# A change to a kernel

A Trainium2 kernel in raw Bass. Each change is traced through the code before it is run; then its result is given, and at the end why.

## The inputs

From the reference program:

~~~python
D_MODEL = 1024
BATCH = 1
SEQ = 2048
DEPTH = 1
DEC_BATCH = 1
DEC_SEQ = 32
PAST_LEN = 1024
CHUNK = 64
D_MIX = 2 * D_MODEL
N_MIX_GROUPS = 4
D_GROUP = D_MIX // N_MIX_GROUPS
CONV_W = 4
LRU_BLOCK = 64
LRU_BLOCKS = D_GROUP // LRU_BLOCK
LRU_C = 8.0
RWKV_HEAD = 64
RWKV_HEADS = D_GROUP // RWKV_HEAD
RWKV_RANK_W = 64
RWKV_RANK_A = 64
RWKV_SHIFT_W = 3 * D_GROUP + RWKV_RANK_W + RWKV_RANK_A
RWKV_DECAY_SCALE = 0.6065306597126334
RWKV_LN_EPS = 64e-5
SSD_HEAD = 64
SSD_HEADS = D_GROUP // SSD_HEAD
SSD_STATE = 64
SSD_GROUPS = 2
SSD_CONV_CH = D_GROUP + 2 * SSD_GROUPS * SSD_STATE
HGRN_HEADS = 8
HGRN_DK = D_GROUP // HGRN_HEADS
HGRN_DV = D_GROUP // HGRN_HEADS
MEM_LEN = 256
MEM_HEADS = 4
MEM_HEAD_DIM = D_MODEL // MEM_HEADS
NORM_EPS = 1e-6
SPLITS = (D_GROUP, D_GROUP, RWKV_SHIFT_W, D_GROUP, SSD_CONV_CH, SSD_HEADS, D_GROUP, D_GROUP, D_GROUP, D_GROUP, D_GROUP)
D_IN_PROJ = 8 * D_GROUP + RWKV_SHIFT_W + SSD_CONV_CH + SSD_HEADS
~~~

The reference program's inputs, by name, type and shape:

~~~text
x_prompt: float32 [1, 2048, 1024]
x_sample: float32 [1, 32, 1024]
state_lru_conv: float32 [1, 1, 3, 512]
state_lru_h: float32 [1, 1, 512]
state_rwkv_shift: float32 [1, 1, 1664]
state_rwkv_wkv: float32 [1, 1, 8, 64, 64]
state_ssd_conv: float32 [1, 1, 3, 768]
state_ssd_h: float32 [1, 1, 8, 64, 64]
state_hgrn_s: float32 [1, 1, 8, 64, 64]
cache_mem_k: float32 [1, 1, 256, 4, 256]
cache_mem_v: float32 [1, 1, 256, 4, 256]
mem_prompt: float32 [1, 256, 1024]
g_pre: float32 [1, 1024]
g_post: float32 [1, 1024]
g_pre_x: float32 [1, 1024]
g_post_x: float32 [1, 1024]
w_in: float32 [1, 1024, 6536]
w_out: float32 [1, 2048, 1024]
lru_conv_w: float32 [1, 4, 512]
lru_conv_b: float32 [1, 512]
lru_w_r: float32 [1, 8, 64, 64]
lru_b_r: float32 [1, 512]
lru_w_i: float32 [1, 8, 64, 64]
lru_b_i: float32 [1, 512]
lru_lambda: float32 [1, 512]
rwkv_mu: float32 [1, 1664]
rwkv_w0: float32 [1, 512]
rwkv_w_up: float32 [1, 64, 512]
rwkv_a0: float32 [1, 512]
rwkv_a_up: float32 [1, 64, 512]
rwkv_k_k: float32 [1, 512]
rwkv_k_a: float32 [1, 512]
rwkv_r_k: float32 [1, 8, 64]
rwkv_ln_g: float32 [1, 512]
rwkv_ln_b: float32 [1, 512]
ssd_conv_w: float32 [1, 4, 768]
ssd_conv_b: float32 [1, 768]
ssd_dt_bias: float32 [1, 8]
ssd_a_log: float32 [1, 8]
ssd_d: float32 [1, 8]
ssd_norm_g: float32 [1, 512]
hgrn_lb_logits: float32 [1, 512]
hgrn_norm_g: float32 [1, 512]
mem_g: float32 [1, 1024]
mem_w_q: float32 [1, 1024, 1024]
mem_w_k: float32 [1, 1024, 1024]
mem_w_v: float32 [1, 1024, 1024]
mem_w_o: float32 [1, 1024, 1024]
~~~

## The kernel

This version passes the check below. Parts that the changes do not touch are left out, as marked.

~~~python
from contextlib import ExitStack
import concourse.bass as bass
from concourse import mybir
F32 = mybir.dt.float32
F32R = mybir.dt.float32r
ALU = mybir.AluOpType
ACT = mybir.ActivationFunctionType
AX_X = mybir.AxisListType.X
P = 128
BANK = 512
D_MODEL = 1024
D_GROUP = 512
CONV_W = 4
HALO = CONV_W - 1
HEADS = 8
HEAD = 64
PAIRS = HEADS // 2
SUB = 32
MEM_LEN = 256
MEM_HEADS = 4
MEM_HEAD_DIM = D_MODEL // MEM_HEADS
# ... lines 22 to 26 left out
NORM_EPS = 1e-6
RWKV_LN_EPS = 64e-5
KT = D_MODEL // P
YT = D_MIX // P
XA, GA, PB, GB, XBC, Z, QD, FD, ID, GD, N_CH_TILES = 0, 4, 8, 21, 25, 31, 35, 39, 43, 47, 51
HK2, HQ2, HQ, HK = XA, GA, QD, FD
RHAT, KAPPA, BNEG, KHAT, RK, RW_V, N_PC_TILES = PB, PB + 4, 51, 55, 59, 63, 67
# ... lines 34 to 37 left out
        self.sem, self.names, self.base, self.seen = sem, table.setdefault(key, []), 1, []
        self.index = {n: k + 1 for k, n in enumerate(self.names)}
# ... lines 40 to 42 left out
        self.base, self.seen = i * len(self.names) + 1, []
# ... lines 44 to 47 left out
    def at(self, name, ago=0):
# ... lines 49 to 53 left out
def load_ln_and_exp(nc, act):
    act.add_instruction(mybir.InstLoadActFuncSet(name=nc.get_next_instruction_name(), act_func_set_id=6,
                                                 engine=mybir.EngineType.Activation, ins=[], outs=[]))
def bc(ap, dim, n):
    v = ap.unsqueeze(dim)
    shape = list(v.shape)
    shape[dim] = n
    return v.broadcast_to(shape)
def next_place(nc):
    return -(-nc.sbuf_base // 32) * 32
def placed(nc, name, shape, dtype, at):
    return nc.alloc_sbuf_tensor_at(name, shape, dtype, offset=at)
# ... lines 66 to 76 left out
def project_pass(nc, x_prompt, x_sample, g_pre, w_in, a, pc, dts, yt, h_ends, r_ends, state_in, states_out, TP, TS):
# ... lines 78 to 80 left out
    NT = TP // P
    LEAD = 4
    M_LAST = TP - (GROUPS - 1) * N
    assert GROUPS * N == TALL and LEAD + N <= BANK and TS <= P and 0 < M_LAST < N
    units = [("dt", Z)]
# ... lines 86 to 100 left out
    EDGES, OUTS, THS = 23, 7, 2
# ... lines 102 to 110 left out
        kind, n = units[u]
        if kind in has_edges:
# ... lines 113 to 118 left out
        if kind in has_tanh:
# ... lines 120 to 122 left out
        made = [(name, u, g) for name in {"dt": (), "conv": (), "forget": (), "query": ("hq", "hq2")}.get(kind, ("out",))]
# ... lines 124 to 146 left out
    with ExitStack() as ctx:
        def sb(name, shape, dtype=F32):
            return ctx.enter_context(nc.sbuf_tensor(f"in_{name}", shape, dtype))
        used = []
        def sem(name):
            used.append(ctx.enter_context(nc.semaphore(f"in_{name}")))
            return used[-1]
        ctx.enter_context(nc.allow_non_contiguous_dma(reason="states and vectors over channels, once"))
# ... lines 155 to 159 left out
        XB = 3
        x_in = [placed(nc, f"in_x_in{j}", [P, D_MODEL], F32, full_at + (2 + j) * KB4) for j in range(XB)]
        assert 5 * KB4 <= 4 * (2 * TALL + 1000)
        rstd = sb("rstd", [P, XB])
        eps = sb("eps", [P, 1])
        one = sb("one", [P, 1])
        tiny = sb("tiny", [P, 1])
        ident = sb("ident", [P, P])
# ... lines 168 to 207 left out
        first = sb("first", [P, N + SUB])
# ... lines 209 to 218 left out
        ps = ctx.enter_context(nc.psum_tensor("in_ps", [P, 8, BANK], F32))
        const_in, link_s, const_made, vectors_in = sem("const_in"), sem("link"), sem("const_made"), sem("vectors_in")
# ... lines 221 to 223 left out
        normed_at, turned, normed = sem("normed_at"), sem("turned"), sem("normed")
# ... lines 225 to 229 left out
        stored = [sem(f"stored{j}") for j in range(OUTS)]
# ... lines 231 to 245 left out
        block = ctx.enter_context(nc.Block())
# ... lines 247 to 256 left out
        vectors = [(lru_b[:, 0, :], col(a["lru_b_r"])), (lru_b[:, 1, :], col(a["lru_b_i"])), (lam[:, :], col(a["lru_lambda"])),
                   (lru_h0[:, :], lru_h_of(state_in)),
                   (rw_b[:, 0, :], col(a["rwkv_w0"])), (rw_b[:, 1, :], col(a["rwkv_a0"])),
                   (rw_vec[:, 0, :], col(a["rwkv_k_k"])), (rw_vec[:, 1, :], col(a["rwkv_k_a"])),
                   (rw_vec[:, 3, :], col(a["rwkv_r_k"].rearrange("a h k -> a (h k)"))),
                   (dt_par[:, 0, :], a["ssd_dt_bias"].broadcast_to([P, HEADS])),
# ... lines 263 to 370 left out
            def link(ins):
                count[0] += 1
                ins.then_inc(link_s, 1)
                pool.wait_ge(link_s, count[0])
# ... lines 375 to 598 left out
        def _(vec):
            MUL, ADD, SUBTRACT = ALU.mult, ALU.add, ALU.subtract
# ... lines 601 to 635 left out
                def link(ins):
                    n_sp[0] += 1
                    ins.then_inc(sp_vec, 1)
                    vec.wait_ge(sp_vec, n_sp[0])
# ... lines 640 to 783 left out
                def link(ins):
                    n[0] += 1
                    ins.then_inc(dt_copied_parts, 1)
                    vec.wait_ge(dt_copied_parts, n[0])
# ... lines 788 to 1060 left out
    def sb(name, shape):
        return ctx.enter_context(nc.sbuf_tensor(f"{tag}_{name}", shape, F32))
    c = {
        "ident": sb("ident", [P, P]),
# ... lines 1065 to 1082 left out
def fill_masks(pool, link, c, L):
    half = [slice(0, 64), slice(64, 128)]
    link(pool.memset(c["ones"][:, :], 1.0 / 512))
    link(pool.memset(c["headones"][:, :], 0.0))
    link(pool.memset(c["headmean"][:, :], 0.0))
# ... lines 1088 to 1096 stand in the diff
    link(pool.memset(c["causal"][:, :, :], 1.0))
    link(pool.memset(c["subcausal"][:, :], 1.0))
# ... lines 1099 to 1106 left out
    for a in half:
        for k, base in ((0, -1), (1, 0)):
# ... lines 1109 to 1112 left out
        link(pool.affine_select(out=v, in_=v, compare_op=ALU.is_ge, fill=0.0, base=0,
                                pattern=[[1, L]], channel_multiplier=-1))
# ... lines 1115 to 1119 left out
        link(pool.affine_select(out=v, in_=v, compare_op=ALU.not_equal, fill=1.0, base=0,
                                pattern=[[-1, L]], channel_multiplier=1))
        for n in c["levels"]:
# ... lines 1123 to 1125 left out
            link(pool.affine_select(out=v, in_=v, compare_op=ALU.is_ge, fill=0.0, base=n - 1,
                                    pattern=[[2 * n, L // (2 * n)], [0, 2 * n]], channel_multiplier=-1))
        v = c["low1"][a, :].rearrange("p (b r) -> p b r", r=2)
        link(pool.affine_select(out=v, in_=v, compare_op=ALU.is_equal, fill=0.0, base=-1,
                                pattern=[[-2, L // 2], [0, 2]], channel_multiplier=1))
class MixerConstants:
    def __init__(self, nc, ctx, w, L, state_in):
        def sb(name, shape):
            return ctx.enter_context(nc.sbuf_tensor(f"mixc_{name}", shape, F32))
        self.L = L
        self.masks = make_masks(nc, ctx, L, "mixc")
        self.kvec = sb("kvec", [P, 3, 4])
        self.gains = sb("gains", [P, 2, 4])
        self.eps = sb("eps", [P, 3])
# ... lines 1140 to 1145 stand in the diff
        self.loads = [
            (self.kvec[:, 0, :], col(w["rwkv_ln_g"])), (self.kvec[:, 1, :], col(w["rwkv_ln_b"])),
            (self.gains[:, 0, :], col(w["ssd_norm_g"])), (self.gains[:, 1, :], col(w["hgrn_norm_g"])),
# ... lines 1149 to 1152 left out
        self.loads += state_views(state_in, self.hg_sample, self.turn)
    def load(self, sync):
        for dst, src in self.loads:
            sync.dma_start(dst, src).then_inc(self.loaded, 16)
# ... lines 1157 to 1162 stand in the diff
    halves = [slice(0, 64), slice(64, 128)]
    out = [(hg[:, :, :], s["hgrn_s"].rearrange("a b (q h) k v -> (h k) (a b q) v", h=2))]
    for h in range(2):
        wk = s["wkv"].rearrange("a b (q h) v k -> h v (a b q) k", h=2)
        out.append((turned[halves[h], 0, :, :], wk[h, :, :, :]))
# ... lines 1168 to 1174 stand in the diff
    halves = [slice(0, 64), slice(64, 128)]
    hrows = [slice(0, L), slice(64, 64 + L)]
    with ExitStack() as ctx:
        def sb(name, shape):
            return ctx.enter_context(nc.sbuf_tensor(f"{tag}_{name}", shape, F32))
        def sem(name):
            return ctx.enter_context(nc.semaphore(f"{tag}_{name}"))
        ctx.enter_context(nc.allow_non_contiguous_dma(reason="vectors over channels, one value per partition, once"))
        c, kvec, gains, eps = constants.masks, constants.kvec, constants.gains, constants.eps
        ps = ctx.enter_context(nc.psum_tensor(f"{tag}_ps", [P, 8, BANK], F32))
# ... lines 1185 to 1211 left out
        bv = by_channel("bv")
# ... lines 1213 to 1224 left out
        hv_tok, hk_key, hs_mid = (of_heads(n, HEAD) for n in ("hv_tok", "hk_key", "hs_mid"))
# ... lines 1226 to 1231 stand in the diff
        states_stored = sem("states_stored")
# ... lines 1233 to 1237 left out
        states_set, turn_pe = sem("states_set"), sem("turn_pe")
# ... lines 1239 to 1256 left out
        block = ctx.enter_context(nc.Block())
# ... lines 1258 to 1281 left out
        def _(sync):
# ... lines 1283 to 1289 left out
            def load(i, j, n):
                cols = bass.ds(i * TT, TT)
                of = lambda t, n: pc[t:t + n, :, cols].rearrange("t p m -> p t m")
                chunks = h_ends[:, :, bass.ds(i * NCH, NCH), :].rearrange("q p c b -> p q c b")
                parts = ((gate_io[j][:, 4:8, :], of(Z, 4)), (hg_in[j][:, 8:20, :], of(QD, 12)), (hg_in[j][:, 0:8, :], of(HK2, 8)),
                         (ends[j][:, :, :, :], chunks), (gate_io[j][:, 0:4, :], of(GB, 4)), (gate_io[j][:, 8:12, :], of(GD, 4)))
                one_by_one(parts, loaded[j], n * 16 * LOADS)
# ... lines 1297 to 1311 left out
            def one_by_one(parts, arrived, first):
                for d, (dst, src) in enumerate(parts):
                    if d:
                        sync.wait_ge(arrived, first + 16 * d)
                        settle()
                    sync.dma_start(dst, src).then_inc(arrived, 16)
            def settle():
                sync.sem_inc(waits_met, 1)
            def store(i, j):
# ... lines 1321 to 1324 left out
                sync.dma_start(yt[0][4:YT, :, bass.ds(i * TT, TT)].rearrange("t p m -> p t m"),
                               gate_io[j][:, :, :]).then_inc(stored, 16)
            def tile(n, j):
# ... lines 1328 to 1333 left out
                store(i, j)
# ... lines 1335 to 1344 stand in the diff
            i = PROMPT - NB
            at_tile(i)
            sync.wait_ge(padded, 7)
            sample_in()
# ... lines 1349 to 1354 stand in the diff
            store(i, i % NB)
            n_out = 0
            for k, (s, state, turned) in enumerate(zip(states_out, states, turns)):
                sync.wait_ge(turned_out, 2 * k + 2)
                for src, dst in state_views(s, state[2], turned):
                    n_out += 1
                    sync.dma_start(dst, src).then_inc(states_stored, 16)
            sync.wait_ge(states_stored, 16 * n_out)
            sync.wait_ge(stored, 16 * PROMPT)
            sync.wait_ge(lru_in, 16)
            sync.wait_ge(ahead_in, 16 * len(ahead))
        def chunk(ap, k):
# ... lines 1367 to 1372 stand in the diff
                pool.wait_ge(*steps.last())
# ... lines 1374 to 1422 left out
            g_f.start(pool)
# ... lines 1424 to 1431 stand in the diff
                act.activation(o, x, fn, scale=scale, **k).then_inc(*a_s.did(name))
# ... lines 1433 to 1450 left out
            def front_norm_ln():
                act.wait_ge(*pe_f.at("yc_ms"))
                f(rms[:, :], ps[:, 0, 0:TT], ACT.Ln, "yc_ln", bias=eps[:, 1:2])
            def front_norm_exp():
# ... lines 1455 to 1465 stand in the diff
                    for k in range(NCH):
                        act.wait_ge(*pe_s.at(f"tu{m}_{k}"))
                        for r in rows:
                            b(tu_inv[r, k, first:2, :, :].rearrange("p a q t -> p (a q t)"), ps[r, 1 + k, first * 4 * L:8 * L],
# ... lines 1470 to 1507 left out
                b(yb2[:, :, w], yb2[:, :, w], ACT.Exp, "yb_rstd", -0.5)
            a_s.start(act)
            a_f.start(act)
# ... lines 1511 to 1518 stand in the diff
            def settle():
                pe.sem_inc(waits_met, 1)
            def tile_of(b, n=4):
                return ps[:, b, 0:n * TT].rearrange("p (q t) -> p q t", q=n)
            def flat(x):
                return x[:, :, :].rearrange("p a b -> p (a b)")
            def turn_states(src_of, bank):
                for k in range(2):
                    for h in halves:
# ... lines 1528 to 1535 stand in the diff
                    pe.wait_ge(*a_s.at(f"hk_key{rows[-1].start}"))
# ... lines 1537 to 1541 left out
            def front_cb(j):
                pe.wait_ge(*v_f.at("seg"))
                settle()
                mm(ps[0:TT, 0, 0:TT], xbc[j][halves[0], 4, :], xbc[j][halves[0], 5, :]).then_inc(*pe_f.did("cb0"))
                pe.wait_ge(*pe_f.last())
                settle()
                mm(ps[0:TT, 0, TT:2 * TT], xbc[j][halves[1], 4, :], xbc[j][halves[1], 5, :]).then_inc(*pe_f.did("cb"))
            def front_x_tok(j, prev):
# ... lines 1550 to 1555 left out
                pe.transpose(ps[0:TT, 0, 0:P], xbc[j][:, 4, :], ident[:, :]).then_inc(*pe_f.did("x_tok"))
# ... lines 1557 to 1574 left out
            def front_norm():
                pe.wait_ge(*a_f.at("yc_square"))
                settle()
                for t in range(4):
# ... lines 1579 to 1593 stand in the diff
                        hh, q = h % 2, h // 2
                        last = mm(ps[hrows[hh], o, (k * PAIRS + q) * width:(k * PAIRS + q + 1) * width],
# ... lines 1596 to 1631 left out
            def body(j, n, more, state, coming):
# ... lines 1633 to 1778 left out
                mm(tile_of(7)[:, :, w], c["headmean"][:, :], yd2[:, :, w]).then_inc(*pe_s.did("yd_ms"))
                pe.wait_ge(*a_s.at("yb_copy"))
                settle()
                mm(tile_of(2)[:, :, w], c["headmean"][:, :], yb[:, :, w]).then_inc(*pe_s.did("yb_mean"))
# ... lines 1783 to 1787 left out
                mm(tile_of(2)[:, :, w], c["headmean"][:, :], yb2[:, :, w]).then_inc(*pe_s.did("yb_var"))
# ... lines 1789 to 1793 left out
        @block.vector
        def _(vec):
            count = [0]
            def link(ins):
# ... lines 1798 to 1810 stand in the diff
                def tt(o, a, b, op, name):
                    vec.tensor_tensor(o, a, b, op).then_inc(*steps.did(name))
                def ts(o, a, s1, s2, op0, op1, name):
# ... lines 1814 to 1818 left out
                def scan(o, a, b, name):
                    flat = [x.rearrange("p a t -> p (a t)") if len(x.shape) == 3 else x for x in (o, a, b)]
                    vec.tensor_tensor_scan(*flat, 0.0, MUL, ADD).then_inc(*steps.did(name))
# ... lines 1822 to 1824 left out
            def four(b):
                return ps[:, b, 0:4 * TT].rearrange("p (q t) -> p q t", q=4)
# ... lines 1827 to 2033 left out
            v_s.iteration(TILES)
# ... lines 2035 to 2206 stand in the diff
        def sb(name, shape, dtype=F32):
            return ctx.enter_context(nc.sbuf_tensor(f"mixo_{name}", shape, dtype))
        def sem(name):
            return ctx.enter_context(nc.semaphore(f"mixo_{name}"))
# ... lines 2211 to 2224 left out
        ident = sb("ident", [P, P])
        small = sb("small", [P, 4])
        assert next_place(nc) <= w_at
        eps = sb("eps", [P, 1])
        ps = ctx.enter_context(nc.psum_tensor("mixo_ps", [P, 8, BANK], F32))
# ... lines 2230 to 2237 left out
        stored = [sem(f"stored{j}") for j in range(2)]
        waits_met = sem("waits_met")
        x_s_in, link_s, fold_made = sem("x_s_in"), sem("link"), sem("fold_made")
        raw_read, part_made, folded = sem("raw_read"), sem("part_made"), sem("folded")
        root_s, root_s_made, made_s, stored_s = sem("root_s"), sem("root_s_made"), sem("made_s"), sem("stored_s")
        block = ctx.enter_context(nc.Block())
# ... lines 2244 to 2248 left out
        def _(sync):
            def load_y(i, j):
                sync.dma_start(y_in[j][:, :, :], yt[:, :, bass.ds(i * P, P)].rearrange("t p m -> p t m")).then_inc(y_loaded[j], 16)
            def load_x(i, j):
                sync.dma_start(x_in[j][:, :], x[0][0, bass.ds(i * P, P), :]).then_inc(x_loaded[j], 16)
            def store(i, j):
                sync.wait_ge(hx_made, i + 1)
                sync.sem_inc(waits_met, 1)
                sync.dma_start(x1_out[0][bass.ds(i * P, P), :], x1[j][:, :]).then_inc(stored[j], 16)
                sync.dma_start(hx_out[0][bass.ds(i * P, P), :], hx[j][:, :]).then_inc(stored[j], 16)
            for j in range(2):
                load_y(j, j)
                load_x(j, j)
            sync.dma_start(gain[:, :], g_post.broadcast_to([P, D_MODEL])).then_inc(gain_in, 16)
            sync.dma_start(x_s[:, :], x[1][0, :, :]).then_inc(x_s_in, 16)
            with sync.Fori(0, TILES // 2 - 1) as n:
                for j in range(2):
                    i = 2 * n + j
                    sync.wait_ge(mixed, i + 1)
                    sync.sem_inc(waits_met, 1)
                    load_y(i + 2, j)
                    sync.wait_ge(x1_made, i + 1)
                    sync.sem_inc(waits_met, 1)
                    load_x(i + 2, j)
                    store(i, j)
            sync.wait_ge(made_s, 3)
            sync.dma_start(x1_out[1][:, :], x_s[:, :]).then_inc(stored_s, 16)
            sync.dma_start(hx_out[1][:, :], part[0:TS, :]).then_inc(stored_s, 16)
            for j in range(2):
                store(TILES - 2 + j, j)
            sync.wait_ge(stored_s, 32)
            for j in range(2):
                sync.wait_ge(stored[j], 32 * (TILES // 2))
        @block.gpsimd
        def _(pool):
            count = [0]
            def link(ins):
                count[0] += 1
                ins.then_inc(link_s, 1)
                pool.wait_ge(link_s, count[0])
            pool.memset(eps[:, :], NORM_EPS).then_inc(eps_made, 1)
            link(pool.memset(ident[:, :], 0.0))
            link(pool.affine_select(out=ident[:, :], in_=ident[:, :], compare_op=ALU.not_equal, fill=1.0,
                                    base=0, pattern=[[-1, P]], channel_multiplier=1))
            for q in range(P // TS):
                r = slice(q * TS, (q + 1) * TS)
                link(pool.tensor_copy(fold[r, :], ident[r, r]))
            pool.sem_inc(fold_made, 1)
# ... lines 2297 to 2407 left out
def cross_pass(nc, T, TS, hx_src, x1_src, y, g_post_x, qk, vo, g_pre_x, w_q, w_o, cache_k, cache_v):
    TILES = T // P
    MT = MEM_LEN // P
    GROUPS = P // TS
    HALF = KT // 2
# ... lines 2413 to 2418 left out
        def sb(name, shape, dtype=F32):
            return ctx.enter_context(nc.sbuf_tensor(f"att_{name}", shape, dtype))
        def sem(name):
            return ctx.enter_context(nc.semaphore(f"att_{name}"))
        ctx.enter_context(nc.allow_non_contiguous_dma(reason="a vector over channels, once"))
# ... lines 2424 to 2437 left out
        eps = sb("eps", [P, 1])
        ident = sb("ident", [P, P])
        fold = sb("fold", [P, TS])
        ring = sb("ring", [P, HALF, D_MODEL])
# ... lines 2442 to 2455 left out
        ps = ctx.enter_context(nc.psum_tensor("att_ps", [P, 8, BANK], F32))
        sample_in, ring_in = sem("sample_in"), sem("ring_in")
        staged, taken = sem("staged"), sem("taken")
# ... lines 2459 to 2461 left out
        link_s, const_made, gain_in = sem("link"), sem("const_made"), sem("gain_in")
# ... lines 2463 to 2468 left out
        inverted, normed = sem("inverted"), sem("normed")
        p_turned, p_high, p_split = sem("p_turned"), sem("p_high"), sem("p_split")
        attended, root_link, rooted = sem("attended"), sem("root_link"), sem("rooted")
        gained, made = sem("gained"), sem("made")
        stored = [sem(f"stored{j}") for j in range(2)]
        waits_met = sem("waits_met")
        block = ctx.enter_context(nc.Block())
# ... lines 2476 to 2545 left out
        def _(pool):
            count = [0]
            def link(ins):
                count[0] += 1
                ins.then_inc(link_s, 1)
                pool.wait_ge(link_s, count[0])
            link(pool.memset(eps[:, :], NORM_EPS))
            link(pool.memset(ident[:, :], 0.0))
            link(pool.affine_select(out=ident[:, :], in_=ident[:, :], compare_op=ALU.not_equal, fill=1.0,
                                    base=0, pattern=[[-1, P]], channel_multiplier=1))
            for h in range(GROUPS):
                r = slice(h * TS, (h + 1) * TS)
                link(pool.tensor_copy(fold[r, :], ident[r, r]))
            pool.sem_inc(const_made, 1)
# ... lines 2560 to 2787 left out
def hybrid_stream_encoder_step(nc, a, outs):
    (y_prompt, y_sample, lru_conv_p, lru_conv_s, lru_h_p, lru_h_s, shift_p, shift_s, wkv_p, wkv_s,
     ssd_conv_p, ssd_conv_s, ssd_h_p, ssd_h_s, hgrn_p, hgrn_s, mem_k, mem_v) = outs
    TP, TS = a["x_prompt"].shape[1], a["x_sample"].shape[1]
    def scratch(name, shape):
        return nc.dram_tensor(name, shape, F32, kind="Internal").ap()
    tokens = (TP, TS)
    pc = scratch("pc", [N_PC_TILES, P, TP + TS])
    h_ends = scratch("h_ends", [4, P, TP // 64 + 1, 2])
    r_ends = scratch("r_ends", [4, P, TP // 64 + 1])
    dts = [scratch(f"dts{g}", [t, 3, HEADS]) for g, t in enumerate(tokens)]
    yt = [scratch(f"yt{g}", [YT, P, t]) for g, t in enumerate(tokens)]
    qk = scratch("qk", [KT, P, D_MODEL])
    vo = scratch("vo", [KT, P, D_MODEL])
# ... lines 2802 to 2804 left out
    prompt_out = dict(zip(names, (lru_conv_p, lru_h_p, shift_p, wkv_p, ssd_conv_p, ssd_h_p, hgrn_p)))
    sample_out = dict(zip(names, (lru_conv_s, lru_h_s, shift_s, wkv_s, ssd_conv_s, ssd_h_s, hgrn_s)))
    over = project_pass(nc, a["x_prompt"], a["x_sample"], a["g_pre"], a["w_in"], a, pc, dts, yt, h_ends, r_ends, sample_in, (prompt_out, sample_out), TP, TS)
    w_at = 229344 - 4 * YT * D_MODEL
    with ExitStack() as outer:
# ... lines 2810 to 2821 stand in the diff
        hx_sample = scratch("hx_sample", [TS, D_MODEL])
        out_pass(nc, TP, TS, yt[0], (a["x_prompt"], a["x_sample"]), (x1, x1_sample), (hx, hx_sample), a["g_post"], w_out, w_at, ahead_in, gate_io0)
    cross_pass(nc, TP, TS, (hx, hx_sample), (x1, x1_sample), (y_prompt, y_sample), a["g_post_x"], qk, vo,
# ... lines 2825 to 2851 left out
~~~

## The check

Each version is built for the chip and then run in the instruction-level simulator with its race detector on. The run must end, and the outputs must be finite and agree with the reference within bounds. A version can fail by a data race, a semaphore race, a deadlock, NaN or inf, wrong values, a read of memory that it has not written, or a refusal by the build. The simulator fills memory that was never written with NaN and refuses most reads of bytes that still belong to an earlier tile. The race detector takes semaphore waits and drains, with what follows from them, as order. Queue order serves between TensorE's matmuls and transposes, except in the row-tile case below; on another engine it does not order a compute instruction's write after an earlier compute instruction's read, whatever the distance. It also counts as data races, when nothing orders them, two engines on one PSUM bank and 32-partition quadrant, reads included; two matmuls from different row tiles of one tiling mode into one bank and quadrant; and two Pool instructions in which different Q7 cores both read or both write the same 16 partitions, the cores being counted from each operand's start partition. A wait on an engine's compute instruction covers its earlier compute instructions. Most reads of SBUF or PSUM bytes last written under another tensor's name are refused, padding included.

## Change 1, to the kernel above

~~~diff
--- before.py
+++ after.py
@@ -1088,9 +1088,6 @@
     for a in half:
         link(pool.memset(c["headones"][a, a], 1.0))
         link(pool.memset(c["headmean"][a, a], 1.0 / 64))
-    link(pool.memset(c["ident"][:, :], 0.0))
-    link(pool.affine_select(out=c["ident"][:, :], in_=c["ident"][:, :], compare_op=ALU.not_equal,
-                            fill=1.0, base=0, pattern=[[-1, P]], channel_multiplier=1))
     link(pool.memset(c["triu"][:, :], 1.0))
     link(pool.affine_select(out=c["triu"][:, :], in_=c["triu"][:, :], compare_op=ALU.is_ge,
                             fill=0.0, base=0, pattern=[[1, P]], channel_multiplier=-1))
@@ -1140,6 +1137,7 @@
         self.turn = sb("turn", [P, 2, PAIRS, HEAD])
         self.hg_sample = sb("hg_sample", [P, PAIRS, HEAD])
         self.made = ctx.enter_context(nc.semaphore("mixc_made"))
+        self.ident_made = ctx.enter_context(nc.semaphore("mixc_ident_made"))
         self.loaded = ctx.enter_context(nc.semaphore("mixc_loaded"))
         col = lambda v: v.rearrange("a (t p) -> p (a t)", p=P)
         halves = [slice(0, 64), slice(64, 128)]
@@ -1157,6 +1155,11 @@
     def make(self, pool, link):
         for k, e in enumerate((1e-12, NORM_EPS, RWKV_LN_EPS)):
             link(pool.memset(self.eps[:, k:k + 1], e))
+        ident = self.masks["ident"]
+        link(pool.memset(ident[:, :], 0.0))
+        link(pool.affine_select(out=ident[:, :], in_=ident[:, :], compare_op=ALU.not_equal,
+                                fill=1.0, base=0, pattern=[[-1, P]], channel_multiplier=1))
+        pool.sem_inc(self.ident_made, 1)
         fill_masks(pool, link, self.masks, self.L)
         pool.sem_inc(self.made, 1)
 def state_views(s, hg, turned):
@@ -1168,7 +1171,8 @@
         sh = s["ssd_h"].rearrange("a b h p n -> p (a b h) n")
         out.append((turned[halves[h], 1, :, :], sh[:, 4 * h:4 * h + 4, :]))
     return out
-def mixer_pass(nc, tag, T, TS, TT, L, pc, h_ends, r_ends, dts, yt, constants, states_out, ahead, ahead_in, top, gate_io0):
+def mixer_pass(nc, tag, T, TS, TT, L, pc, h_ends, r_ends, dts, yt, constants, states_out, ahead, ahead_in, top, gate_io0,
+               over, mem_prompt, mem_weights, mem_gains, mem_out, folded):
     NCH, NSUB = TT // L, L // SUB
     NB = 2
     rows = [slice(0, P)]
@@ -1226,6 +1230,32 @@
         yd, yd2 = by_channel("yd"), by_channel("yd2")
         turns = [seg[:, 0:4, :].rearrange("p a (b v) -> p (a b) v", v=HEAD).rearrange("p (k q) v -> p k q v", k=2), constants.turn]
         assert next_place(nc) <= top, next_place(nc)
+        MT = MEM_LEN // P
+        memT = placed(nc, f"{tag}_memT", [P, KT, MEM_LEN], F32, top)
+        wqT = [placed(nc, f"{tag}_wqT{j}", [P, KT, P], F32, top + 4 * j * KT * P) for j in range(2)]
+        kvT = placed(nc, f"{tag}_kvT", [P, 2, KT, MEM_LEN], F32, top + 4 * KT * MEM_LEN)
+        ring = placed(nc, f"{tag}_ring", [P, KT, D_MODEL], F32, top + 12 * KT * MEM_LEN)
+        stage = placed(nc, f"{tag}_stage", [P, 2, D_MODEL], F32, top + 12 * KT * MEM_LEN + 4 * KT * D_MODEL)
+        mem_gain = [bv[:, 0, KT * k:KT * k + KT] for k in range(2)]
+        mem_rstd = bv[:, 1, 0:MT]
+        mem_in, mem_link, mem_scaled = sem("mem_in"), sem("mem_link"), sem("mem_scaled")
+        slot_in = [sem(f"slot_in{c}") for c in range(KT)]
+        slots_read, filled, emptied = sem("slots_read"), sem("filled"), sem("emptied")
+        staged_out = [sem(f"staged_out{j}") for j in range(2)]
+        pool_link = sem("pool_link")
+        units = [("memT", m, half) for m in range(MT) for half in range(2)]
+        units += [("kv", (0, m), half) for m in range(MT) for half in range(2)]
+        units += [("kvT", (0, 0), 0), ("kvT", (0, 0), 1), ("kv", (1, 0), 0), ("kvT", (0, 1), 0), ("kvT", (0, 1), 1),
+                  ("kv", (1, 0), 1), ("kv", (1, 1), 0), ("kvT", (1, 0), 0), ("kvT", (1, 0), 1), ("kv", (1, 1), 1),
+                  ("wqT", 0, 0), ("wqT", 0, 1), ("kvT", (1, 1), 0), ("kvT", (1, 1), 1)]
+        for t in range(1, KT):
+            units += [("wqT", t, 0), ("wqT", t, 1), ("qk", t - 1, 0), ("qk", t - 1, 1)]
+        units += [("qk", KT - 1, 0), ("qk", KT - 1, 1)]
+        units += [("vo", t, half) for t in range(KT) for half in range(2)]
+        unit_at = {u: n for n, u in enumerate(units)}
+        staged = [("kv", (a, m)) for a in range(2) for m in range(MT)] + [("qk", t) for t in range(KT)] + [("vo", t) for t in range(KT)]
+        UNIT_BANKS = (1, 2)
+        first_of = lambda kind, what: unit_at[kind, what, 0]
         in_loaded = [sem(f"in_loaded{j}") for j in range(NB)]
         loaded = [sem(f"loaded{j}") for j in range(NB)]
         stored = sem("stored")
@@ -1335,10 +1365,26 @@
                 sync.wait_ge(stored, i * 16 + 16)
                 settle()
                 load(i + 2, j, n + 1)
+            def load_slot(use, c):
+                if use:
+                    sync.wait_ge(slots_read, KT * (use - 1) + c + 1)
+                sync.dma_start(ring[:, c, :], mem_weights[use][0, c * P:(c + 1) * P, :]).then_inc(slot_in[c], 16)
+            sync.sem_clear(range(over[0].num, over[-1].num + 1))
+            sync.dma_start(stage[:, :, :], mem_prompt[0, :, :].rearrange("(m p) d -> p m d", p=P)).then_inc(mem_in, 16)
+            for dst, g in zip(mem_gain, mem_gains):
+                sync.dma_start(dst, g.rearrange("a (k p) -> p (a k)", p=P)).then_inc(mem_in, 16)
+            for c in range(KT):
+                load_slot(0, c)
+            constants.load(sync)
             load_in(0, 0, 0)
             load(0, 0, 0)
+            for c in range(KT):
+                load_slot(1, c)
             load_in(1, 1, 0)
             load(1, 1, 0)
+            for use in (2, 3):
+                for c in range(KT):
+                    load_slot(use, c)
             with sync.Fori(0, PROMPT // NB - 1) as n:
                 for j in range(NB):
                     tile(n, j)
@@ -1349,6 +1395,8 @@
             store(i, i % NB)
             sync.wait_ge(stored, 16 * (i + 1))
             sample_rest()
+            for j in range(2):
+                sync.wait_ge(staged_out[j], 16 * (len(staged) // 2))
             one_by_one(ahead, ahead_in, 0)
             i = PROMPT - 1
             at_tile(i)
@@ -1367,6 +1415,12 @@
             return ap[..., k * L:(k + 1) * L]
         @block.gpsimd
         def _(pool):
+            made = [0]
+            def link(ins):
+                made[0] += 1
+                ins.then_inc(pool_link, 1)
+                pool.wait_ge(pool_link, made[0])
+            constants.make(pool, link)
             pool.wait_ge(constants.loaded, 16 * len(constants.loads))
             def mul(steps, o, a, b, name, op=ALU.mult):
                 pool.tensor_tensor(o, a, b, op).then_inc(*steps.did(name))
@@ -1424,8 +1478,46 @@
             each_tile(pool, front, body, pads)
         @block.scalar
         def _(act):
-            act.wait_ge(constants.made, 1)
             load_ln_and_exp(nc, act)
+            def memory(first, count):
+                for n in range(first, first + count):
+                    name, k, half = units[n]
+                    src = ps[:, UNIT_BANKS[n % 2], :]
+                    of = lambda x: x.rearrange("p (k t) -> p k t", t=P)
+                    act.wait_ge(filled, n + 1)
+                    if name == "memT":
+                        for c in range(4 * half, 4 * half + 4):
+                            last = act.activation(memT[:, c, k * P:(k + 1) * P], of(src)[:, c % 4, :], ACT.Identity, scale=mem_gain[0][:, c:c + 1])
+                    elif name == "kvT":
+                        a, m = k
+                        last = act.activation(kvT[:, a, 4 * half:4 * half + 4, m * P:(m + 1) * P], of(src), ACT.Copy)
+                    elif name == "wqT":
+                        last = act.activation(wqT[k % 2][:, 4 * half:4 * half + 4, :], of(src), ACT.Copy)
+                    else:
+                        o = staged.index((name, k))
+                        if o < 2:
+                            act.wait_ge(filled, first_of("kv", (0, 0)))
+                        else:
+                            act.wait_ge(staged_out[o % 2], 16 * (o // 2))
+                        dst = stage[:, o % 2, half * BANK:(half + 1) * BANK]
+                        if name == "qk":
+                            last = act.activation(dst, src, ACT.Identity, scale=mem_gain[1][:, k:k + 1])
+                        else:
+                            last = act.activation(dst, src, ACT.Copy)
+                    last.then_inc(emptied, 1)
+                    if name in ("kv", "qk", "vo") and half:
+                        act.wait_ge(emptied, n + 1)
+                        dst = folded[0][k, :, :] if name == "qk" else folded[1][k, :, :] if name == "vo" else \
+                            mem_out[k[0]][0, 0].rearrange("(m p) h d -> p m (h d)", p=P)[:, k[1], :]
+                        act.dma_start(dst, stage[:, o % 2, :]).then_inc(staged_out[o % 2], 16)
+            act.wait_ge(mem_in, 48)
+            for m in range(MT):
+                act.activation(kvT[:, m, 0:4, :].rearrange("p k t -> p (k t)"), stage[:, m, :], ACT.Square, accum_out=mem_rstd[:, m:m + 1]).then_inc(mem_link, 1)
+            act.wait_ge(constants.ident_made, 1)
+            act.wait_ge(mem_link, MT)
+            act.activation(mem_rstd, mem_rstd, ACT.Ln, scale=1.0 / D_MODEL, bias=eps[:, 1:2]).then_inc(mem_link, 1)
+            act.wait_ge(mem_link, MT + 1)
+            act.activation(mem_rstd, mem_rstd, ACT.Exp, scale=-0.5).then_inc(mem_link, 1)
             def f(o, x, fn, name, scale=1.0, **k):
                 act.activation(o, x, fn, scale=scale, **k).then_inc(*a_f.did(name))
             def b(o, x, fn, name, scale=1.0, **k):
@@ -1455,11 +1547,17 @@
                 act.wait_ge(*a_f.last())
                 f(rms[:, :], rms[:, :], ACT.Exp, "yc_rms", -0.5)
             def front():
+                memory(0, 6)
+                act.wait_ge(constants.made, 1)
                 front_ssd()
+                memory(6, 2)
                 front_b_tok()
+                memory(8, 5)
                 front_square()
+                memory(13, 1)
                 front_norm_ln()
                 front_norm_exp()
+                memory(14, len(units) - 14)
             def body(j, n, more, now, coming):
                 def level(m):
                     first = 1 if m == c["levels"][-1] else 0
@@ -1511,8 +1609,6 @@
             each_tile(act, front, body)
         @block.tensor
         def _(pe):
-            pe.wait_ge(constants.made, 1)
-            pe.wait_ge(constants.loaded, 16 * len(constants.loads))
             ident = c["ident"]
             def mm(o, a, b, start=True, stop=True):
                 return pe.matmul(o, a, b, start=start, stop=stop)
@@ -1528,8 +1624,54 @@
                         for q in range(PAIRS):
                             last = mm(ps[h, bank + k, q * HEAD:(q + 1) * HEAD], src_of(k)[h, q, :], ident[h, h])
                 last.then_inc(turn_pe, 1)
-            turn_states(lambda k: constants.turn[:, k, :, :], 0)
-            pe.wait_ge(states_set, 1)
+            def memory(first, count):
+                for n in range(first, first + count):
+                    name, k, half = units[n]
+                    bank = UNIT_BANKS[n % 2]
+                    four = lambda t: ps[:, bank, (t % 4) * P:(t % 4 + 1) * P]
+                    ts = range(4 * half, 4 * half + 4)
+                    cols = slice(half * BANK, (half + 1) * BANK)
+                    if n >= 2:
+                        pe.wait_ge(emptied, n - 1)
+                    if name == "memT":
+                        pe.wait_ge(mem_scaled, k + 2)
+                        for t in ts:
+                            last = pe.transpose(four(t), stage[:, k, t * P:(t + 1) * P], ident[:, :])
+                    elif name == "kv":
+                        a, m = k
+                        pe.wait_ge(emptied, first_of("kv", (0, 0)))
+                        for t in range(KT):
+                            pe.wait_ge(slot_in[t], 16 * (a + 1))
+                            last = mm(ps[:, bank, :], memT[:, t, m * P:(m + 1) * P], ring[:, t, cols], t == 0, t == KT - 1)
+                            if m == MT - 1 and half and t < KT - 1:
+                                last.then_inc(slots_read, 1)
+                        if m == MT - 1 and half:
+                            pe.sem_inc(slots_read, 1)
+                    elif name == "kvT":
+                        a, m = k
+                        pe.wait_ge(emptied, unit_at["kv", k, half] + 1)
+                        for t in ts:
+                            last = pe.transpose(four(t), stage[:, staged.index(("kv", k)) % 2, t * P:(t + 1) * P], ident[:, :])
+                    elif name == "wqT":
+                        pe.wait_ge(slot_in[k], 16 * 3)
+                        for t in ts:
+                            last = pe.transpose(four(t), ring[:, k, t * P:(t + 1) * P], ident[:, :])
+                    elif name == "qk":
+                        pe.wait_ge(emptied, max(unit_at["wqT", k, half], unit_at["kvT", (0, MT - 1), half]) + 1)
+                        for h in range(2 * half, 2 * half + 2):
+                            for d in range(2):
+                                last = mm(ps[:, bank, (h % 2) * MEM_LEN:(h % 2 + 1) * MEM_LEN],
+                                          wqT[k % 2][:, 2 * h + d, :], kvT[:, 0, 2 * h + d, :], d == 0, d == 1)
+                    else:
+                        pe.wait_ge(emptied, unit_at["kvT", (1, MT - 1), 1] + 1)
+                        for d in range(2):
+                            t = 2 * (k // MT) + d
+                            pe.wait_ge(slot_in[t], 16 * 4)
+                            last = mm(ps[:, bank, :], kvT[:, 1, t, (k % MT) * P:(k % MT + 1) * P], ring[:, t, cols], d == 0, d == 1)
+                    last.then_inc(filled, 1)
+                    if name == "wqT" and half:
+                        pe.wait_ge(filled, n + 1)
+                        pe.sem_inc(slots_read, 1)
             def front_sums(j, prev):
                 if prev:
                     pe.wait_ge(*v_s.at("att"))
@@ -1579,15 +1721,30 @@
                     last = mm(ps[:, 0, 0:TT], c["ones"][:, :], yc2[:, t, :], t == 0, t == 3)
                 last.then_inc(*pe_f.did("yc_ms"))
             def front():
+                pe.wait_ge(constants.ident_made, 1)
+                memory(0, 6)
+                pe.wait_ge(constants.made, 1)
+                pe.wait_ge(constants.loaded, 16 * len(constants.loads))
+                turn_states(lambda k: constants.turn[:, k, :, :], 3)
+                pe.wait_ge(states_set, 1)
                 in_ready(pe, 0, 0)
                 front_sums(0, False)
+                memory(6, 1)
                 front_cb(0)
+                memory(7, 1)
                 front_x_tok(0, False)
+                memory(8, 3)
                 front_ssd(0, prompt)
+                memory(11, 3)
                 front_norm()
+                memory(14, 1)
                 head_scores(0)
+                memory(15, 3)
                 head_level()
+                memory(18, 6)
                 head_nt(0)
+                memory(24, len(units) - 24)
+                pe.wait_ge(emptied, len(units))
             def by_head(o, left, right, width):
                 for k in range(NCH):
                     for h in range(HEADS):
@@ -1798,13 +1955,18 @@
                 count[0] += 1
                 ins.then_inc(vec_link, 1)
                 vec.wait_ge(vec_link, count[0])
+            vec.wait_ge(mem_in, 48)
+            vec.tensor_scalar(mem_gain[1], mem_gain[1], float(MEM_HEAD_DIM) ** -0.5, None, ALU.mult).then_inc(mem_scaled, 1)
+            vec.wait_ge(mem_link, MT + 2)
+            for m in range(MT):
+                vec.tensor_scalar(stage[:, m, :], stage[:, m, :], mem_rstd[:, m:m + 1], None, ALU.mult).then_inc(mem_scaled, 1)
             vec.wait_ge(constants.made, 1)
             vec.wait_ge(constants.loaded, 16 * len(constants.loads))
             for s in (prompt[0][0][:, :, :], prompt[1][:, :, :], prompt[2][:, :, :]):
                 link(vec.memset(s, 0.0))
             vec.wait_ge(turn_pe, 1)
             for k, s in enumerate((sample[0][0], sample[1])):
-                link(vec.tensor_copy(s[:, :, :].rearrange("p q v -> p (q v)"), ps[:, k, 0:4 * HEAD]))
+                link(vec.tensor_copy(s[:, :, :].rearrange("p q v -> p (q v)"), ps[:, 3 + k, 0:4 * HEAD]))
             vec.sem_inc(states_set, 1)
             MUL, ADD, SUBTRACT = ALU.mult, ALU.add, ALU.subtract
             def makers(steps):
@@ -2035,172 +2197,6 @@
             vec.wait_ge(*v_s.before())
             v_l.iteration(PROMPT)
             finish(PROMPT % NB, valid(False))
-def memory_pass(nc, mem_prompt, mem_g, w_k, w_v, w_q, w_o, g_pre_x, mem_k, mem_v, qk, vo, over, mixer_constants):
-    MT = MEM_LEN // P
-    with ExitStack() as ctx:
-        def sb(name, shape):
-            return ctx.enter_context(nc.sbuf_tensor(f"mem_{name}", shape, F32))
-        def sem(name):
-            return ctx.enter_context(nc.semaphore(f"mem_{name}"))
-        ctx.enter_context(nc.allow_non_contiguous_dma(reason="vectors over channels, once"))
-        wq = sb("wq", [P, KT, D_MODEL])
-        wqT = sb("wqT", [P, KT, D_MODEL])
-        wo_at = next_place(nc)
-        w_half = [[sb(f"w_half{a}{j}", [P, KT, BANK]) for j in range(2)] for a in range(2)]
-        wo = placed(nc, "mem_wo", [P, KT, D_MODEL], F32, wo_at)
-        mem = sb("mem", [P, MT, D_MODEL])
-        memT = sb("memT", [P, KT, MEM_LEN])
-        kv = sb("kv", [P, 2, MT, D_MODEL])
-        kvT = sb("kvT", [P, 2, KT, MEM_LEN])
-        out = [sb(f"out{j}", [P, D_MODEL]) for j in range(2)]
-        gains = sb("gains", [P, 2, KT])
-        rstd = sb("rstd", [P, MT])
-        eps = sb("eps", [P, 1])
-        ident = sb("ident", [P, P])
-        ps = ctx.enter_context(nc.psum_tensor("mem_ps", [P, 8, BANK], F32))
-        loaded, wo_in = sem("loaded"), sem("wo_in")
-        wq_in = [sem(f"wq_in{k}") for k in range(KT)]
-        half_in = [[sem(f"half_in{a}{j}") for j in range(2)] for a in range(2)]
-        link_s, const_made, act_link = sem("link"), sem("const_made"), sem("act_link")
-        normed, filled, emptied = sem("normed"), sem("filled"), sem("emptied")
-        kv_stored, stored = sem("kv_stored"), [sem(f"stored{j}") for j in range(2)]
-        block = ctx.enter_context(nc.Block())
-        fills = [("wqT", k) for k in range(KT)]
-        fills += [("memT", m) for m in range(MT)]
-        fills += [("kv", (a, m)) for a in range(2) for m in range(MT)]
-        fills += [("kvT", (a, m)) for a in range(2) for m in range(MT)]
-        fills += [("qk", k) for k in range(KT)]
-        fills += [("vo", k) for k in range(KT)]
-        at = {f: n for n, f in enumerate(fills)}
-        pair = lambda n: slice(2 * (n % 4), 2 * (n % 4) + 2)
-        n_out = {}
-        for f in fills:
-            if f[0] in ("qk", "vo"):
-                n_out[f] = len(n_out)
-        @block.sync
-        def _(sync):
-            sync.sem_clear(range(over[0].num, over[-1].num + 1))
-            sync.dma_start(mem[:, :, :], mem_prompt[0, :, :].rearrange("(m p) d -> p m d", p=P)).then_inc(loaded, 16)
-            sync.dma_start(gains[:, 0, :], mem_g.rearrange("a (k p) -> p (a k)", p=P)).then_inc(loaded, 16)
-            sync.dma_start(gains[:, 1, :], g_pre_x.rearrange("a (k p) -> p (a k)", p=P)).then_inc(loaded, 16)
-            rows_of = lambda w: w[0, :, :].rearrange("(k p) n -> p k n", p=P)
-            for k in range(KT):
-                sync.dma_start(wq[:, k, :], w_q[0, k * P:(k + 1) * P, :]).then_inc(wq_in[k], 16)
-            for a, w in enumerate((w_k, w_v)):
-                for half in range(2):
-                    sync.dma_start(w_half[a][half][:, :, :], rows_of(w)[:, :, half * BANK:(half + 1) * BANK]).then_inc(half_in[a][half], 16)
-            mixer_constants.load(sync)
-            sync.wait_ge(filled, at[("kv", (0, MT - 1))] + 1)
-            sync.dma_start(wo[:, :, :], rows_of(w_o)).then_inc(wo_in, 16)
-            sync.wait_ge(emptied, at[("kv", (1, MT - 1))] + 1)
-            for a, dst in enumerate((mem_k, mem_v)):
-                sync.dma_start(dst[0, 0].rearrange("(m p) h d -> p m (h d)", p=P), kv[:, a, :, :]).then_inc(kv_stored, 16)
-            sync.wait_ge(kv_stored, 32)
-        @block.gpsimd
-        def _(pool):
-            count = [0]
-            def link(ins):
-                count[0] += 1
-                ins.then_inc(link_s, 1)
-                pool.wait_ge(link_s, count[0])
-            link(pool.memset(eps[:, :], NORM_EPS))
-            link(pool.memset(ident[:, :], 0.0))
-            link(pool.affine_select(out=ident[:, :], in_=ident[:, :], compare_op=ALU.not_equal, fill=1.0,
-                                    base=0, pattern=[[-1, P]], channel_multiplier=1))
-            pool.sem_inc(const_made, 1)
-            mixer_constants.make(pool, link)
-            for f, n in n_out.items():
-                name, k = f
-                pool.wait_ge(emptied, at[f] + 1)
-                dst = qk if name == "qk" else vo
-                pool.dma_start(dst[k, :, :], out[n % 2][:, :]).then_inc(stored[n % 2], 16)
-            for j in range(2):
-                pool.wait_ge(stored[j], 16 * (len(n_out) // 2))
-        @block.scalar
-        def _(act):
-            load_ln_and_exp(nc, act)
-            act.wait_ge(const_made, 1)
-            act.wait_ge(loaded, 48)
-            for m in range(MT):
-                act.activation(out[m][:, :], mem[:, m, :], ACT.Square, accum_out=rstd[:, m:m + 1]).then_inc(act_link, 1)
-            act.wait_ge(act_link, MT)
-            act.activation(rstd[:, :], rstd[:, :], ACT.Ln, scale=1.0 / D_MODEL, bias=eps[:, :]).then_inc(act_link, 1)
-            act.wait_ge(act_link, MT + 1)
-            act.activation(rstd[:, :], rstd[:, :], ACT.Exp, scale=-0.5).then_inc(act_link, 1)
-        @block.vector
-        def _(vec):
-            for n, (name, k) in enumerate(fills):
-                if n == KT // 2:
-                    vec.wait_ge(act_link, MT + 2)
-                    for m in range(MT):
-                        vec.tensor_scalar(mem[:, m, :], mem[:, m, :], rstd[:, m:m + 1], None, ALU.mult).then_inc(normed, 1)
-                vec.wait_ge(filled, n + 1)
-                b = ps[:, pair(n), :]
-                turned = b.rearrange("p b (k t) -> p (b k) t", t=P)
-                flat = b.rearrange("p b t -> p (b t)")
-                if name == "memT":
-                    ins = vec.tensor_tensor(memT[:, :, k * P:(k + 1) * P], turned, bc(gains[:, 0, :], 2, P), ALU.mult)
-                elif name == "kv":
-                    ins = vec.tensor_copy(kv[:, k[0], k[1], :], flat)
-                elif name == "wqT":
-                    ins = vec.tensor_copy(wqT[:, :, k * P:(k + 1) * P], turned)
-                elif name == "kvT":
-                    ins = vec.tensor_copy(kvT[:, k[0], :, k[1] * P:(k[1] + 1) * P], turned)
-                else:
-                    o = n_out[(name, k)]
-                    vec.wait_ge(stored[o % 2], 16 * (o // 2))
-                    if name == "qk":
-                        ins = vec.tensor_scalar(out[o % 2][:, :], flat, gains[:, 1, k:k + 1],
-                                                float(MEM_HEAD_DIM) ** -0.5, ALU.mult, ALU.mult)
-                    else:
-                        ins = vec.tensor_copy(out[o % 2][:, :], flat)
-                ins.then_inc(emptied, 1)
-        @block.tensor
-        def _(pe):
-            pe.wait_ge(const_made, 1)
-            for n, (name, k) in enumerate(fills):
-                b = ps[:, pair(n), :]
-                cols = lambda c: b[:, c // 4, (c % 4) * P:(c % 4 + 1) * P]
-                if n >= 4:
-                    pe.wait_ge(emptied, n - 3)
-                if name == "memT":
-                    pe.wait_ge(normed, k + 1)
-                    for c in range(KT):
-                        last = pe.transpose(cols(c), mem[:, k, c * P:(c + 1) * P], ident[:, :])
-                elif name == "kv":
-                    a, m = k
-                    pe.wait_ge(emptied, at[("memT", MT - 1)] + 1)
-                    for half in range(2):
-                        pe.wait_ge(half_in[a][half], 16)
-                        for c in range(KT):
-                            last = pe.matmul(b[:, half, :], memT[:, c, m * P:(m + 1) * P], w_half[a][half][:, c, :],
-                                             start=c == 0, stop=c == KT - 1)
-                elif name == "wqT":
-                    pe.wait_ge(wq_in[k], 16)
-                    for c in range(KT):
-                        last = pe.transpose(cols(c), wq[:, k, c * P:(c + 1) * P], ident[:, :])
-                elif name == "kvT":
-                    a, m = k
-                    pe.wait_ge(emptied, at[("kv", (1, MT - 1))] + 1)
-                    for c in range(KT):
-                        last = pe.transpose(cols(c), kv[:, a, m, c * P:(c + 1) * P], ident[:, :])
-                elif name == "qk":
-                    c = k
-                    pe.wait_ge(emptied, at[("kvT", (1, MT - 1))] + 1)
-                    for h in range(MEM_HEADS):
-                        for d in range(2):
-                            last = pe.matmul(b[:, h // 2, (h % 2) * MEM_LEN:(h % 2 + 1) * MEM_LEN],
-                                             wqT[:, 2 * h + d, c * P:(c + 1) * P], kvT[:, 0, 2 * h + d, :],
-                                             start=d == 0, stop=d == 1)
-                else:
-                    c = k
-                    pe.wait_ge(wo_in, 16)
-                    for half in range(2):
-                        for d in range(2):
-                            t = 2 * (c // MT) + d
-                            last = pe.matmul(b[:, half, :], kvT[:, 1, t, (c % MT) * P:(c % MT + 1) * P],
-                                             wo[:, t, half * BANK:(half + 1) * BANK], start=d == 0, stop=d == 1)
-                last.then_inc(filled, 1)
 def out_pass(nc, T, TS, yt, x, x1_out, hx_out, g_post, w_raw, w_at, w_in, y_s):
     TILES = T // P
     with ExitStack() as ctx:
@@ -2810,12 +2806,11 @@
         gate_io0 = outer.enter_context(nc.sbuf_tensor("gate_io0", [P, 12, P], F32))
         with ExitStack() as ctx:
             constants = MixerConstants(nc, ctx, a, 64, sample_in)
-            memory_pass(nc, a["mem_prompt"], a["mem_g"], a["mem_w_k"], a["mem_w_v"], a["mem_w_q"], a["mem_w_o"],
-                        a["g_pre_x"], mem_k, mem_v, qk, vo, over, constants)
             w_out = placed(nc, "w_out_sb", [P, YT, D_MODEL], F32, w_at)
             ahead_in = nc.alloc_semaphore("ahead_in")
             ahead = [(w_out[:, k, :], a["w_out"][0, k * P:(k + 1) * P, :]) for k in range(YT)]
-            mixer_pass(nc, "mixp", TP, TS, P, 64, pc, h_ends, r_ends, dts, yt, constants, (prompt_out, sample_out), ahead, ahead_in, w_at, gate_io0)
+            mixer_pass(nc, "mixp", TP, TS, P, 64, pc, h_ends, r_ends, dts, yt, constants, (prompt_out, sample_out), ahead, ahead_in, w_at, gate_io0,
+                       over, a["mem_prompt"], (a["mem_w_k"], a["mem_w_v"], a["mem_w_q"], a["mem_w_o"]), (a["mem_g"], a["g_pre_x"]), (mem_k, mem_v), (qk, vo))
         x1 = scratch("x1", [TP, D_MODEL])
         hx = scratch("hx", [TP, D_MODEL])
         x1_sample = scratch("x1_sample", [TS, D_MODEL])
~~~

### Trace

1. The hunks in order.
 - `fill_masks` loses the `ident` memset and select. `MixerConstants` gains `ident_made`, and `make` builds `ident` before `fill_masks`.
 - `mixer_pass` gains arguments, five placed tensors from `top`, aliases in `bv`, 17 semaphores and the list `units`.
 - Sync gains `load_slot`, the clear of `over`, the memory loads and a wait on `staged_out`.
 - Pool makes the constants.
 - Act and PE gain `memory`, woven into `front`, on PSUM banks 1 and 2. `turn_states` moves from bank 0 to bank 3.
 - Vector scales `mem_gain[1]` and `stage`.
 - `memory_pass` and its call go.

2. Space. `w_at` = 229344 - 4·16·1024 = 163808 = `top`. `memT` covers +0..8192, and `wqT[0]` and `wqT[1]` lie at +0 and +4096 over it. `kvT` covers +8192..24576, `ring` +24576..57344, and `stage` +57344..65536. The end is 229344, exactly the end of `w_out`. No overflow is added.

3. Unit numbers. memT is 0..3, kv(0,0) 4,5, kv(0,1) 6,7, kvT(0,0) 8,9, kv(1,0) 10 and 13, kvT(0,1) 11,12. Then kv(1,1) is 14 and 17, kvT(1,0) 15,16, wqT0 18,19, kvT(1,1) 20,21, then wqT and qk alternate to 51, and vo is 52..67. The total is 68. Act's calls cover 6+2+5+1+54 = 68. PE's cover 6+1+1+3+3+1+3+6+44 = 68.

4. Does `wqT` overwrite `memT` while it is read? Act's first `wqT` write is unit 18, after `act.wait_ge(filled, n + 1)` = 19. The last `memT` reader is unit 17, earlier on PE, so it is covered. `wqT` is read only after being written under its own name.

5. The start. Act waits `mem_in` 48, the sum of three DMAs. The two Square outputs go into `kvT`, and the accumulators into `mem_rstd`. `act.wait_ge(constants.ident_made, 1)` covers `eps`, since Pool's linked memsets precede that increment. Vector waits `mem_link` 4, then scales `stage`; PE waits `mem_scaled` 2 and 3. `mem_gain[1]` is scaled first on Vector, and act's qk units come after fills that waited on `mem_scaled`. Ordered. Whether the front functions write `bv` is left out.

6. `stage` reuse. kv(0,0) is o=0 and waits `filled` 4, so all memT transposes have read. kv(1,0), o=2, waits `staged_out[0]` 16; kvT(0,0), units 8 and 9, is covered by `filled` 11. kv(1,1), unit 14, follows kvT(0,1), units 11 and 12. qk0, o=4, waits 32. The store waits `emptied` n+1, and both halves are written by then. Twenty stores over two slots make 160 each, matching `16 * (len(staged) // 2)`. This closes.

7. Banks 1 and 2. Unit n uses `UNIT_BANKS[n % 2]`, and PE waits `emptied` n-1, so unit n-2 has been read. Unit 2 waits 1 and unit 67 waits 66. In qk, two groups share a bank, but each finishes before the next starts. Which banks the `head_*` functions use is left out.

8. Deadlock? PE unit 8 needs `emptied` 7, which act gives after `front_ssd`, whose PE sums stand before unit 6. Unit 10 needs unit 8 emptied, after act's `front_b_tok`; its PE source is in left-out lines. Unit 16 needs unit 14 emptied, after `front_norm_ln`, whose `yc_ms` PE issues before unit 14. Sync's `load_slot(1, c)` waits on unit 7, which needs tile 0, constants, the memory loads and the use 0 slots, all issued before. No cycle shows in print.

9. Ring release. Sync writes `ring[:, c, :]` after `sync.wait_ge(slots_read, KT * (use - 1) + c + 1)`. For use 1 the thresholds are 1..8. The increments come from unit 7 (a=0, m=1, half 1). Matmuls t = 0..6 carry `last.then_inc(slots_read, 1)`. Matmul 7 carries `filled`, and the eighth increment is the bare `pe.sem_inc(slots_read, 1)`.

10. Is that eighth increment ordered after the matmuls? No wait stands between matmul 7 and it. The line `last.then_inc(filled, 1)` attaches to matmul 7 and adds no wait to the increment. The Trainium skill's PSUM page says that an increment on a sequencer instruction fires once prior instructions are dispatched, not completed. Eight matmuls fit in the 64-deep TensorE queue, so the bare increment can land while matmul 0 still runs.

11. Consequence with numbers. `slots_read` can become 1 from the bare increment, meeting the wait for slot 0 that matmul 0 should meet. The value 2 can then come from matmul 0 alone, and so on: each threshold c+1 can be met without matmul c. At threshold 8, matmuls 0..6 plus the bare increment suffice, and matmul 7 may still read `ring[:, 7, half]` when the use 1 DMA overwrites it. Unit 17 repeats this for thresholds 9..16.

12. Does another wait repair it? Sync does not wait on `filled` or `emptied` before these loads. `pe.wait_ge(slot_in[t], 16 * (a + 1))` orders arrivals before reads only. In the wqT branch, `pe.wait_ge(filled, n + 1)` stands before `pe.sem_inc(slots_read, 1)`, so thresholds 17..24 are sound. The kv branch has no such line. The other bare increments in print, such as `states_set`, `made` and `ident_made`, follow linked waits. The suspicion stands.

13. The rest. Use 3 loads wait on wqT(c). The `ahead` loads over the whole area wait on all of `staged_out`, which follows every PE read through `filled`. `turn_states` writes banks 3 and 4, Vector reads `3 + k`, and PE waits `states_set`. `sem_clear` of `over` now runs beside the mixer's semaphores; whether their numbers meet depends on left-out lines.

14. Weighing. The visible fault is the unordered bare increment on `slots_read`: a wait in sync can be met by it instead of the matmul it is counted for, with a possible overwrite of `ring` behind it. The semaphore is met before the DMA bytes, so a semaphore race ranks first and a data race on `ring` second. A pass is possible if the detector orders the bare increment behind the matmuls on its own engine. The forecast is a semaphore race.

Verdict before the run: it fails with a semaphore race (chance of passing: 35 in 100).

### Result

The version failed with a semaphore race.

~~~text
SemaphoreRace: SP (I-9353) waits for semaphore $197 mixp_slots_read >= 1, which can be met by PE (I-10982) (incremented it to 1) and also by PE (I-10997) (incremented it to 8): on hardware the wait may pass after either.
~~~

## Trying a fix

Steps 9 to 11 found this: slots_read >= 1 is met by I-10982, unit 7's first matmul, or by I-10997, the bare pe.sem_inc raising it to 8. That increment must follow matmul 7's completion. The wqT tail already waits on filled first; sharing it also mends unit 17.

~~~diff
--- before.py
+++ after.py
@@ -1646,6 +1646,4 @@
                             if m == MT - 1 and half and t < KT - 1:
                                 last.then_inc(slots_read, 1)
-                        if m == MT - 1 and half:
-                            pe.sem_inc(slots_read, 1)
                     elif name == "kvT":
                         a, m = k
@@ -1670,5 +1668,5 @@
                             last = mm(ps[:, bank, :], kvT[:, 1, t, (k % MT) * P:(k % MT + 1) * P], ring[:, t, cols], d == 0, d == 1)
                     last.then_inc(filled, 1)
-                    if name == "wqT" and half:
+                    if half and (name == "wqT" or (name == "kv" and k[1] == MT - 1)):
                         pe.wait_ge(filled, n + 1)
                         pe.sem_inc(slots_read, 1)
~~~

The wait for filled n + 1 completes matmul 7 and, with it, the seven counted matmuls before the bare increment fires. Units 7 and 17 still give eight increments each, so thresholds 1 to 24 keep their meaning. PE waits only on its own issued matmul, so no cycle is added. The remaining risk is a fault hidden behind the first: early use of bv, the banks of the head functions, or the clearing of over, all resting on left-out lines. Chance of passing: 72 in 100.

The patched version passed the check.

The pass confirms that waiting on `filled` before the last count clears the semaphore race; the patched version was not run on a chip. This cures the fault: the eighth count now follows the completion of the matmuls it stands for. PE gives up issuing its next instruction while the last matmul of units 7 and 17 still runs. Unit 17's share of the mend was not tested alone.

## Why change 1 failed

The rule comes from the Trainium skill's PSUM page: a sequencer instruction waits only for earlier instructions to be dispatched, so its increment is no completion signal. Before the change, `memory_pass` reloaded over the weight halves on `filled`, which the last reading matmul carried itself. A chip could be harmed: each threshold from 1 to 16 can be met one matmul early, letting a DMA overwrite weights still being read; not run.

The trace in hindsight. Steps 10 and 11 decided it, and both hold: the bare increment has no wait before it, and threshold 1 can be met by it instead of matmul 0. Step 1 miscounts the placed tensors, which are six and not five, since `wqT` is two. The recounts of 68 units and of the thresholds 1 to 8, 9 to 16 and 17 to 24 hold, and step 12 rightly reads the `wqT` increment as waited. Step 12 is too wide about the other bare increments: those of `waits_met` in `settle` follow ordinary waits, not linked ones, and no wait on `waits_met` is in print. Step 8 on front order, and steps 5, 7 and 13 in part, rested on left-out lines. The patched version shares those parts and passed, so the check raises nothing on the deadlock, bank and `sem_clear` doubts. The overwrite of `ring`, ranked second, was not reported; in the patched version each release follows the matmuls that read its slot.

To carry over. Where an engine counts releases with the completions of its instructions and adds a later count by a bare `sem_inc`, check that the bare count is ordered after the completions counted before it, or after each earlier wait that it could meet; otherwise it can stand in for one of them. Where the bare count itself releases bytes, it must also follow the last read of those bytes.
